# A change to a kernel

A Trainium2 kernel in Tile. Each change is traced through the code before it is run; then its result is given, and at the end why.

## The inputs

From the reference program:

~~~python
D_MODEL = 1024
BATCH = 1
SEQ = 128
DEPTH = 2
DEC_BATCH = 1
DEC_SEQ = 512
PAST_LEN = 128
GRID_W = 64
N_BRANCH = 4
BRANCH_W = D_MODEL // 2
D_FF = 4 * D_MODEL
EPS = 1e-6
NEG_INF = -1e30
QBLK = 128
ROPE_BASE = 10000.0
SSD_HEAD_DIM = 64
SSD_HEADS = BRANCH_W // SSD_HEAD_DIM
SSD_GROUPS = 2
SSD_STATE = 64
SSD_CONV_W = 7
SSD_CHUNK = 128
SSD_XBC = BRANCH_W + 2 * SSD_GROUPS * SSD_STATE
S5_GROUP = 16
S5_GROUPS = BRANCH_W // S5_GROUP
S5_STATE = 64
DIFF_HEAD_DIM = 64
DIFF_HEADS = BRANCH_W // (2 * DIFF_HEAD_DIM)
WIN_HEAD_DIM = 64
WIN_HEADS = BRANCH_W // WIN_HEAD_DIM
WIN_KV_HEADS = 2
WIN_GROUP = WIN_HEADS // WIN_KV_HEADS
WINDOW = 128
BAND_BLK = 128
IN_SIZES = (BRANCH_W, SSD_XBC, 2 * SSD_HEADS, BRANCH_W,
            2 * DIFF_HEADS * DIFF_HEAD_DIM, 2 * DIFF_HEADS * DIFF_HEAD_DIM, 2 * DIFF_HEADS * DIFF_HEAD_DIM,
            WIN_HEADS * WIN_HEAD_DIM, WIN_KV_HEADS * WIN_HEAD_DIM, WIN_KV_HEADS * WIN_HEAD_DIM)
D_IN = sum(IN_SIZES)
~~~

The reference program's inputs, by name, type and shape:

~~~text
x_prompt: float32 [1, 128, 1024]
x_sample: float32 [1, 512, 1024]
state_ssd: float32 [1, 2, 2, 8, 64, 64]
state_s5: float32 [1, 2, 2, 2, 32, 64]
cache_diff_k: float32 [1, 2, 128, 4, 2, 64]
cache_diff_v: float32 [1, 2, 128, 4, 128]
cache_win_k: float32 [1, 2, 128, 2, 64]
cache_win_v: float32 [1, 2, 128, 2, 64]
c: float32 [1, 1024]
c_ctx: float32 [1024]
w_mod: float32 [2, 1024, 6144]
b_mod: float32 [2, 6144]
g_norm1: float32 [2, 1024]
g_norm2: float32 [2, 1024]
w_in: float32 [2, 1024, 4112]
ssd_conv_w: float32 [2, 7, 768]
ssd_conv_b: float32 [2, 768]
ssd_dt_bias: float32 [2, 2, 8]
ssd_a_log: float32 [2, 2, 8]
ssd_d: float32 [2, 8]
ssd_norm_g: float32 [2, 512]
s5_lam_re: float32 [2, 2, 32, 64]
s5_lam_im: float32 [2, 2, 32, 64]
s5_log_step: float32 [2, 2, 32]
s5_b_re: float32 [2, 2, 32, 64, 16]
s5_b_im: float32 [2, 2, 32, 64, 16]
s5_c_re: float32 [2, 2, 32, 16, 64]
s5_c_im: float32 [2, 2, 32, 16, 64]
s5_d: float32 [2, 512]
s5_w_glu: float32 [2, 512, 1024]
s5_b_glu: float32 [2, 1024]
diff_qn_g: float32 [2, 64]
diff_kn_g: float32 [2, 64]
diff_lambda: float32 [2, 4, 64]
diff_subln_g: float32 [2, 128]
win_qn_g: float32 [2, 64]
win_kn_g: float32 [2, 64]
win_sink: float32 [2, 8]
w_branch: float32 [2, 4, 512, 1024]
w_gate: float32 [2, 1024, 4096]
b_gate: float32 [2, 4096]
w_out: float32 [2, 1024, 1024]
w_fc1: float32 [2, 1024, 4096]
w_fc2: float32 [2, 4096, 1024]
~~~

## The kernel

This version passes the check below. Parts that the changes do not touch are left out, as marked.

~~~python
import functools
import itertools
import math
from contextlib import ExitStack
import numpy as np
import concourse.bass as bass
import concourse.bacc as bacc
import concourse.tile as tile
from concourse import bass_utils, mybir
from concourse._compat import with_exitstack
F32 = mybir.dt.float32
F32R = mybir.dt.float32r
BF16 = mybir.dt.bfloat16
I32 = mybir.dt.int32
AF = mybir.ActivationFunctionType
ALU = mybir.AluOpType
AX = mybir.AxisListType
PSUM = bass.MemoryType.PSUM
DRAM = bass.MemoryType.DRAM
D = 1024
L = 2
NCTX = 128
NLAT = 512
T = NCTX + NLAT
NT = T // 128
HF = T // 2
KT = D // 128
DFF = 4 * D
BW = 512
EPS = 1e-6
NEG = -1e30
NI = 81
WN = 544
TOK_PANELS = ("wkv", "z0", "z1", "wq0", "wq1", "dq0", "dq1", "dk0", "dk1", "dv0", "dv1")
TWO_PI = 2.0 * math.pi
AHEAD = 2000
VISIT = 600
NORM_POOL = (1, 4, 7)
NTAIL = 3
RINGS = dict(
    t1=3, tx=4, tq=6, ty=2, tw=5, td=5, nt=4, wa=3, wr=4, wh=4, wl=4, fh=10,
)
ENG = dict(
# ... lines 44 to 46 left out
LOW = 3
WM = 14
PLAN = dict(
# ... lines 50 to 64 left out
def hybrid_body(ctx: ExitStack, tc: tile.TileContext, a: dict, o: dict, dbg: dict):
    nc = tc.nc
    sp = nc.sync
    cp = ctx.enter_context(tc.tile_pool(name="cp", bufs=1))
    hp = ctx.enter_context(tc.tile_pool(name="hp", bufs=1))
    wp = ctx.enter_context(tc.tile_pool(name="wp", bufs=3))
    tp = ctx.enter_context(tc.tile_pool(name="tp", bufs=2))
    top = {}
    pp = ctx.enter_context(tc.tile_pool(name="pp", bufs=2, space=PSUM))
    dp = ctx.enter_context(tc.tile_pool(name="dp", bufs=1, space=DRAM))
    uid = [0]
    def nm(s):
        uid[0] += 1
        return f"{s}_{uid[0]}"
    def dump(name, ap, sl=None):
        if name in dbg:
            sp.dma_start(out=dbg[name] if sl is None else sl(dbg[name]), in_=ap)
    def const(name, shape, dt=F32):
        t = cp.tile(list(shape), dt, tag=name, name=name)
        return t
    soon, late = [], []
    def load_const(name, src, shape, into):
        t = const(name, shape)
        into.append((t, src))
        return t
    def load_all(pairs):
        for t, src in pairs:
            sp.dma_start(out=t, in_=src)
    cs = const("cs", [128, KT, 2])
    sp.dma_start(out=cs, in_=a["c_t"])
    def dn():
        return pp.tile([128, 512], F32, tag="dn", name=nm("dn"), bufs=2)
    def pa():
        return pp.tile([128, 512], F32, tag="pa", name=nm("pa"), bufs=1)
    def pb1():
        return pp.tile([128, 512], F32, tag="pb", name=nm("pb"), bufs=1)
    def mx():
        return pp.tile([128, 2, 512], F32, tag="mx", name=nm("mx"), bufs=2)
    def tmp(shape, tag, dt=F32, bufs=2):
        return tp.tile(list(shape), dt, tag=tag, name=nm(tag), bufs=bufs)
    def eng(step):
        return nc.gpsimd if ENG[step] == "p" else nc.vector
    def ring(tag, cols, where="pool"):
        def get(shape, name, dt=F32):
            n = int(np.prod(shape[1:]))
            t = top[where].tile([128, cols], dt, tag=tag, name=nm(name), bufs=RINGS[tag])[:, :n]
            if len(shape) == 2:
                return t
            letters = "abcdef"[: len(shape) - 1]
            dims = dict(zip(letters, shape[1:]))
            return t.rearrange(f"p ({' '.join(letters)}) -> p {' '.join(letters)}", **dims)
        return get
# ... lines 117 to 119 left out
    def wa(shape, name):
        return ring("wa", 1024, "ada" if "ada" in top else "pool")(shape, name)
    def big(shape, tag, dt=F32, bufs=1, where="pool"):
        return top[where].tile(list(shape), dt, tag=tag, name=nm(tag), bufs=bufs)
# ... lines 124 to 149 left out
    def sub_lo(out, full, hi, engine=None):
        if engine is None:
            lo_turn[0] += 1
            engine = nc.gpsimd if lo_turn[0] % LOW == 0 else nc.vector
        engine.tensor_tensor(out=out, in0=full, in1=hi, op=ALU.subtract)
    def load_raw(src, n=512):
        raw = wp.tile([128, WN], F32, tag="wr", name=nm("wr"), bufs=RINGS["wr"])[:, :n]
        sp.dma_start(out=raw, in_=src)
        return raw
    def load_w(src, n=512, extra=False, ahead=AHEAD):
        with tc.high_priority(offset=ahead):
            raw = load_raw(src, n)
            if extra:
                hi, lo = (big([128, 512], "x" + w, F32R, bufs=2) for w in "hl")
            else:
                hi = wp.tile([128, WN], F32R, tag="wh", name=nm("wh"), bufs=RINGS["wh"])[:, :n]
                lo = wp.tile([128, WN], F32R, tag="wl", name=nm("wl"), bufs=RINGS["wl"])[:, :n]
            nc.scalar.copy(out=hi, in_=raw)
            sub_lo(lo, raw, hi)
        return hi, lo
    def load_ws(src, extra=False, ahead=AHEAD):
        return [load_w(src[:, i * 512:(i + 1) * 512], extra=extra, ahead=ahead) for i in range(2)]
    def mm3_step(ps, stationary, moving, first, last):
        (sh, sl), (vh, vl) = stationary, moving
        nc.tensor.matmul(ps, sh, vh, start=first, stop=False)
        nc.tensor.matmul(ps, sh, vl, start=False, stop=False)
        nc.tensor.matmul(ps, sl, vh, start=False, stop=last)
    def mm3(ps, terms):
        for i, term in enumerate(terms):
            mm3_step(ps, *term, i == 0, i == len(terms) - 1)
    def split_w(w, kk):
        hi, lo = w[kk // 4]
        c0 = (kk % 4) * 128
        return hi[:, c0:c0 + 128], lo[:, c0:c0 + 128]
    def hsl(act, k, hf):
        hi, lo = act
        return hi[:, k, hf * HF:(hf + 1) * HF], lo[:, k, hf * HF:(hf + 1) * HF]
    def dense(src, act, evac):
        w = load_ws(src)
        for hf in range(2):
            ps = dn()
            mm3(ps[:, :HF], [(split_w(w, k), hsl(act, k, hf)) for k in range(KT)])
            evac(hf, ps[:, :HF])
    def dense23(srcs, act, evacs):
        ws = [load_ws(src, extra=i > 1) for i, src in enumerate(srcs)]
        def half(hf):
            for w, evac in zip(ws, evacs):
                ps = dn()
                mm3(ps[:, :HF], [(split_w(w, k), act(k, hf)) for k in range(KT)])
                evac(hf, ps[:, :HF])
                yield
        return half
    def streams(hf):
        if hf == 0:
            return [(0, 0, NCTX), (1, NCTX, HF)]
        return [(1, 0, HF)]
    cpad = const("cpad", [128, KT, 32])
    nc.vector.memset(cpad, 0.0)
    cth = tmp([128, KT, 2], "cth", bufs=1)
    nc.scalar.activation(out=cth, in_=cs, func=AF.Tanh, scale=0.5)
    csg = tmp([128, KT, 2], "csg", bufs=1)
    nc.vector.tensor_scalar(out=csg, in0=cth, scalar1=0.5, scalar2=0.5, op0=ALU.mult, op1=ALU.add)
# ... lines 212 to 214 left out
    crt = tmp([128, 16], "crt", bufs=1)
    nc.scalar.activation(out=crt, in_=cr, func=AF.Tanh, scale=0.5)
    nc.vector.tensor_scalar(out=crt, in0=crt, scalar1=0.5, scalar2=0.5, op0=ALU.mult, op1=ALU.add)
    nc.vector.tensor_tensor(out=cr, in0=cr, in1=crt, op=ALU.mult)
    c_d = dp.tile([128, 16], F32, name="c_d")
# ... lines 220 to 231 left out
        nc.scalar.copy(out=row, in_=acc[:, :n * 256])
# ... lines 233 to 242 left out
    def adaln_ahead(l, parts, after=()):
# ... lines 244 to 246 left out
                def raw(part, n, q=q, halves=halves):
                    if n // 2 not in halves:
                        halves[n // 2] = wa([128, 1024], "wa")
                        sp.dma_start(out=halves[n // 2], in_=a["w_mod"][part * 4 + q, n // 2])
                    return halves[n // 2][:, (n % 2) * 512:(n % 2) * 512 + 512]
# ... lines 252 to 259 left out
    def cond_rows():
        cb = big([128, 2, D], "cb")
        sp.dma_start(out=cb.rearrange("p s k -> p (s k)"), in_=c_d.rearrange("a b -> (a b)").unsqueeze(0).to_broadcast((128, 2 * D)))
        return cb
    def adaln_rows(l, parts, cb, after=()):
# ... lines 265 to 278 left out
    def step(gen, n=1):
        for _ in range(n):
            next(gen, None)
# ... lines 282 to 285 left out
    def make_gsc(l, which, k0=0, n=KT):
        sc = mods[l][:, (1 + 3 * which) * 8 + k0:(1 + 3 * which) * 8 + k0 + n, :]
        t = tmp([128, KT, 2], "gsct")[:, :n]
        nc.vector.tensor_scalar(out=t, in0=sc, scalar1=1.0, scalar2=None, op0=ALU.add)
        nc.vector.tensor_tensor(
            out=gscs[l][:, which, k0:k0 + n], in0=t,
            in1=gnorm[l][:, which, k0:k0 + n].unsqueeze(2).to_broadcast((128, n, 2)), op=ALU.mult,
        )
    def square_into(acc, x, k, hf):
        ct = slice(hf * HF, (hf + 1) * HF)
        if k == 0:
            nc.scalar.activation(out=acc[:, ct], in_=x[:, k, ct], func=AF.Square)
        else:
            sq = t1([128, HF], "sq")
            nc.scalar.activation(out=sq, in_=x[:, k, ct], func=AF.Square)
            nc.vector.tensor_tensor(out=acc[:, ct], in0=acc[:, ct], in1=sq, op=ALU.add)
    def norm_factor(acc, hf):
        n, w = 4, HF // 4
        ps = pa()
        for t in range(n):
            c0 = hf * HF + t * w
            ins = nc.tensor.matmul(ps[:w, t:t + 1], acc[:, c0:c0 + w], ones1, start=True, stop=True)
        return rsqrt(ps[:w, 0:n], n, 1.0 / D, rows=w), ins
    def norm_spread(r, rb, hf):
        n, w = 4, HF // 4
        for t in range(n):
            ins = nc.tensor.matmul(
                rb[:, hf, t * w:(t + 1) * w], r[:, t:t + 1].to_broadcast((w, 128)), ident[:w, :w], start=True, stop=True
            )
        return ins
    def norm_mod(l, which, x, rb, hf, hh, hl):
        cs = slice(hf * HF, (hf + 1) * HF)
        for k in range(KT):
# ... lines 319 to 328 left out
            if k in NORM_POOL:
                for ct, v, shift in parts:
                    nc.scalar.activation(out=v, in_=v, func=AF.Identity, bias=shift)
                nc.scalar.copy(out=hh[:, k, cs], in_=h)
                sub_lo(hl[:, k, cs], h, hh[:, k, cs], nc.gpsimd)
            else:
                for ct, v, shift in parts:
                    nc.scalar.activation(out=hh[:, k, ct], in_=v, func=AF.Identity, bias=shift)
                    nc.vector.scalar_tensor_tensor(
                        out=hl[:, k, ct], in0=v, scalar=shift, in1=hh[:, k, ct], op0=ALU.add, op1=ALU.subtract
                    )
            yield
    def norm(l, which, x, acc, hh, hl, plan, tail, head):
# ... lines 342 to 344 left out
        def rest(what, hf):
            for _ in gens[what][hf]:
                pass
        def total(hf):
            nonlocal last
            if sums[hf] is None:
                rest("t", hf)
                sums[hf], last = norm_factor(acc, hf)
        spread = set()
        def broadcast(hf):
            nonlocal last
            if hf not in spread:
                spread.add(hf)
                total(hf)
                last = norm_spread(sums[hf], rb, hf)
        def make():
            if "d" not in gens:
                for hf in range(2):
                    rest("t", hf)
                half = head()
                gens["d"] = [half(hf) for hf in range(2)]
        for what in plan:
# ... lines 367 to 377 left out
            else:
# ... lines 379 to 384 left out
                else:
                    with tc.issue_after(last.ins):
                        step(gens[what][hf])
        for hf in range(2):
# ... lines 389 to 391 left out
        for hf in range(2):
            rest("d", hf)
    s5m = {}
    def s5_build(l, where, after):
        pr_d = dp.tile([8, 128, 2, 512], F32, name=f"s5p{l}")
        q_d = dp.tile([8, 128, 2, 512], F32, name=f"s5q{l}")
        k_d = dp.tile([32, 32, 8, 128], F32, name=f"s5k{l}")
        def small(tag, n=32, bufs=1):
            if tag in ("t1", "t2"):
                return big([128, 4, 32], "s5_" + tag, bufs=bufs, where=where)[:, 0]
            return big([128, n], "s5_" + tag, bufs=bufs, where=where)
# ... lines 403 to 409 left out
        step = small("step")
        nc.scalar.activation(out=step, in_=prm[:, 2], func=AF.Exp)
        zr = small("zr")
        nc.vector.tensor_tensor(out=zr, in0=lre, in1=step, op=ALU.mult)
        zi = small("zi")
        nc.vector.tensor_tensor(out=zi, in0=lim, in1=step, op=ALU.mult)
        mag = small("mag")
        nc.scalar.activation(out=mag, in_=zr, func=AF.Exp)
        trig = []
        for w, shift in (("c", 0.25), ("s", 0.0)):
# ... lines 420 to 435 left out
            nc.vector.tensor_scalar(
                out=red, in0=red, scalar1=3.1415925, scalar2=-3.1415925, op0=ALU.min, op1=ALU.max
            )
            res = small("trig" + w)
            nc.scalar.activation(out=res, in_=red, func=AF.Sin)
            trig.append(res)
        pw = big([128, 2, 9, 32], "s5pw", where=where)
# ... lines 443 to 447 left out
        def double(re, im, n, n0):
            shape = (128, n, 32)
            xr, xi = re(1, n + 1), im(1, n + 1)
            yr, yi = (v(n0, n0 + 1).to_broadcast(shape) for v in (re, im))
            for out, (p0, q0), (p1, q1), op in (
                (re, (xr, yr), (xi, yi), ALU.subtract), (im, (xr, yi), (xi, yr), ALU.add)
            ):
                t1, t2 = (big([128, 4, 32], "s5_" + t, where=where)[:, :n] for t in ("t1", "t2"))
                nc.vector.tensor_tensor(out=t1, in0=p0, in1=q0, op=ALU.mult)
                nc.vector.tensor_tensor(out=t2, in0=p1, in1=q1, op=ALU.mult)
                nc.vector.tensor_tensor(out=out(n0 + 1, n0 + n + 1), in0=t1, in1=t2, op=op)
# ... lines 459 to 466 left out
        ap_d = dp.tile([128, 8, 3, 32], F32, name=f"s5ap{l}")
# ... lines 468 to 495 left out
        def bc(x32, g0, n):
            return x32[:, g0:g0 + 4].unsqueeze(2).to_broadcast((128, 4, n))
        def cmul(out, xr, yr, xi, yi, op, shape):
            u, v = (big(shape, t, bufs=2 if where == "build" else 1, where=where) for t in ("s5u", "s5v"))
            nc.vector.tensor_tensor(out=u, in0=xr, in1=yr, op=ALU.mult)
            nc.gpsimd.tensor_tensor(out=v, in0=xi, in1=yi, op=ALU.mult)
            nc.vector.tensor_tensor(out=out, in0=u, in1=v, op=op)
# ... lines 503 to 522 left out
            def ei(ri):
                return pin[:, ri].rearrange("p s g -> p g s")[:, g0:g0 + 4].unsqueeze(2).to_broadcast(shape)
            def em(ri):
                return bt[:, ri].unsqueeze(3).to_broadcast(shape)
# ... lines 527 to 539 left out
            def ex(pt, ri):
                return pt[:, ri].rearrange("p s g -> p g s")[:, g0:g0 + 4].unsqueeze(3).to_broadcast(shape)
            def eb(mt, ri):
                return mt[:, ri].unsqueeze(2).to_broadcast(shape)
# ... lines 544 to 577 left out
        def ev(hf, ps):
            if hf == 0:
                rng = ((0, NCTX, 0), (NCTX, HF, 17))
            else:
                rng = ((0, HF, 41),)
            for c0, c1, i0 in rng:
                nc.scalar.copy(
                    out=us[:, ::-1, i0:i0 + (c1 - c0) // 8].rearrange("p s i -> p i s"),
                    in_=ps[:, c0:c1].rearrange("p (i s) -> p i s", s=8),
                )
        return ev
    def s5_first(l, act, u_d, tiles):
        us = [t[:, :8 * NI].rearrange("p (s i) -> p s i", i=NI) for t in tiles]
        half = dense23([a["w_u"][l, f] for f in range(2)], functools.partial(hsl, act), [s5_store(u) for u in us])
        def stored(hf):
            for u, d, _ in zip(us, u_d, half(hf)):
                if hf:
                    nc.scalar.dma_start(out=d, in_=u)
                yield
        return stored
    def s5_project(l, act, u_d):
        for f in range(2, 4):
            us = tx([128, 8, NI], "us")
            dense(a["w_u"][l, f], act, s5_store(us))
            nc.scalar.dma_start(out=u_d[f], in_=us)
            yield
    def s5_in(l, u_d, var):
        pr_d, _, _, ap_d = s5m[l]
        both = big([128, 5248], "B", bufs=2, where="outer")
        U = both[:, :32 * NI].rearrange("p (g i) -> p g i", i=NI)
# ... lines 608 to 636 left out
        def advance(dst, src, re, im, n):
            shp = (128, n, 2, 32)
            for v, x in ((src, re), (src[:, :, ::-1], im)):
                t = tw([128, n, 2, 32], "sc")
                nc.vector.tensor_tensor(out=t, in0=v.to_broadcast(shp), in1=x.to_broadcast(shp), op=ALU.mult)
                nc.vector.tensor_tensor(out=dst, in0=dst, in1=t, op=ALU.add)
# ... lines 643 to 684 left out
    def s5_gather(l, y_d):
        gi = branch_tiles()
        for b in range(4):
            yr = tw([128, 8, NI], "yr")
            sp.dma_start(out=yr, in_=y_d[b * 128:(b + 1) * 128])
            for c0, c1, i0 in ((0, NCTX, 0), (NCTX, T, 17)):
                src = yr[:, :, i0:i0 + (c1 - c0) // 8].rearrange("p t i -> p i t")
                hi = gi[0][:, b, c0:c1].rearrange("p (i t) -> p i t", t=8)
                lo = gi[1][:, b, c0:c1].rearrange("p (i t) -> p i t", t=8)
                nc.scalar.copy(out=hi, in_=src)
                sub_lo(lo, src, hi, nc.vector)
        return gi
    def s5_glu(l, glu_in, y):
# ... lines 698 to 701 left out
        for f in range(4):
            w = load_ws(a["w_glu"][l, f])
            for hf in range(2):
# ... lines 705 to 707 left out
                sg = t1([128, HF], "sg")
                nc.scalar.activation(out=sg, in_=pb[:, :HF], func=AF.Tanh, bias=bh[:, f:f + 1], scale=0.5)
                nc.vector.tensor_scalar(out=sg, in0=sg, scalar1=0.5, scalar2=0.5, op0=ALU.mult, op1=ALU.add)
                yf = t1([128, HF], "yf")
# ... lines 712 to 719 left out
    def branch_tiles():
        y = big([128, 5248], "B", F32R, bufs=2, where="outer")[:, :8 * T].rearrange("p (w f t) -> p w f t", w=2, t=T)
        return [y[:, 0], y[:, 1]]
# ... lines 723 to 736 left out
    def ssd_project(l, act, r):
# ... lines 738 to 743 left out
        for f in range(6):
# ... lines 745 to 747 left out
            def ev(hf, ps, xp=xp):
                if hf == 0:
                    nc.scalar.copy(out=xp[:, 3:3 + NCTX], in_=ps[:, 0:NCTX])
                    nc.scalar.copy(out=xp[:, 137:137 + HF - NCTX], in_=ps[:, NCTX:HF])
                else:
                    nc.scalar.copy(out=xp[:, 137 + HF - NCTX:137 + NLAT], in_=ps)
# ... lines 754 to 762 left out
            th = xp[:, 0:646]
            nc.scalar.activation(out=th, in_=cv, func=AF.Tanh)
            if f < 4:
                nc.vector.scalar_tensor_tensor(out=cv, in0=th, scalar=1.0, in1=cv, op0=ALU.add, op1=ALU.mult)
# ... lines 767 to 780 left out
    def ssd_core(l, r, dtx):
# ... lines 782 to 786 left out
        def small(name):
            return td(sh, name)
# ... lines 789 to 791 left out
        nc.vector.scalar_tensor_tensor(out=e, in0=x, scalar=-1.0, in1=x, op0=ALU.mult, op1=ALU.min)
        nc.scalar.activation(out=e, in_=e, func=AF.Exp)
        s2 = small("dt2")
        nc.vector.tensor_scalar(out=s2, in0=e, scalar1=2.0, scalar2=None, op0=ALU.add)
# ... lines 796 to 803 left out
        dt = tmp(sh, "dtd", bufs=1)
        nc.vector.scalar_tensor_tensor(out=dt, in0=x, scalar=0.0, in1=p, op0=ALU.max, op1=ALU.add)
        al = tmp([128, 16], "dal", bufs=1)
        nc.scalar.activation(out=al, in_=prm[:, 1], func=AF.Exp)
        dta = tmp(sh, "dtA", bufs=1)
        nc.vector.scalar_tensor_tensor(
# ... lines 810 to 820 left out
        eac = tmp([128, 2, NT, 8], "deac", bufs=1)
        nc.scalar.activation(out=eac, in_=ac, func=AF.Exp)
        pr = mx()
        for c in range(NT):
# ... lines 825 to 830 left out
        ar_d = dp.tile([2, 8, T], F32, name=f"acum{l}")
# ... lines 832 to 840 left out
        for c in range(NT):
# ... lines 842 to 851 left out
            def times(v, name):
                t = tx([128, BW], name)
                eng(name[1:]).tensor_tensor(
                    out=t.rearrange("p (h e) -> p h e", e=64), in0=xv, in1=v.unsqueeze(2).to_broadcast(b64), op=ALU.mult
                )
                return t
# ... lines 858 to 860 left out
            for g in range(2):
# ... lines 862 to 864 left out
                for h in range(4):
                    n = 4 * g + h
                    nc.scalar.activation(out=md[:, h], in_=cm[:, 0, g], func=AF.Copy, scale=dt[:, c, n:n + 1])
                    nc.vector.scalar_tensor_tensor(
                        out=md[:, h], in0=cm[:, 1, g], scalar=dt[:, c, 8 + n:9 + n], in1=md[:, h], op0=ALU.mult,
# ... lines 870 to 879 left out
                eng("mn").tensor_tensor(out=ee, in0=ee, in1=mf, op=ALU.min)
                nc.scalar.activation(out=ee, in_=ee, func=AF.Exp)
                for d in range(2):
                    nc.vector.tensor_tensor(
# ... lines 884 to 905 left out
        for g in range(2):
            gr = slice(64 * g, 64 * g + 64)
            nc.scalar.activation(out=cd[gr], in_=cl[gr, :, :, 4 * g:4 * g + 4], func=AF.Exp)
        s0 = sall[:, NT]
        starts = [[None] * NT, [None] * NT]
# ... lines 911 to 944 left out
    def ssd_finish(l, y, act, var):
# ... lines 946 to 948 left out
        for i in range(2):
            def evz(t, ps, i=i):
                th = t1([128, 256], "zth")
                nc.scalar.activation(out=th, in_=ps, func=AF.Tanh, scale=0.5)
                nc.vector.scalar_tensor_tensor(out=th, in0=th, scalar=1.0, in1=ps, op0=ALU.add, op1=ALU.mult)
                yz = y[:, t, i * 256:(i + 1) * 256]
                eng("z").tensor_tensor(out=yz, in0=yz, in1=th, op=ALU.mult)
            tok_proj(l, 1 + i, act, evz)
            yield
        for c in range(NT):
            t = tx([128, BW], "sot")
            nc.scalar.activation(out=t, in_=y[:, c], func=AF.Square, accum_out=ss[:, c:c + 1])
        rs = rsqrt(ss, NT, 0.25 / BW)
        nc.vector.tensor_scalar(out=gn, in0=gn, scalar1=0.5, scalar2=None, op0=ALU.mult)
# ... lines 963 to 969 left out
    def to_branch(yo, ys, t, gain, f0=0):
        pt = pa()
        for f, y in enumerate(ys):
            nc.tensor.transpose(pt[:, f * 128:(f + 1) * 128], y, ident)
        ct = slice(t * 128, (t + 1) * 128)
        for f in range(len(ys)):
            src = pt[:, f * 128:(f + 1) * 128]
            nc.scalar.activation(out=yo[0][:, f0 + f, ct], in_=src, func=AF.Copy, scale=gain(f))
            nc.vector.scalar_tensor_tensor(
                out=yo[1][:, f0 + f, ct], in0=src, scalar=gain(f), in1=yo[0][:, f0 + f, ct],
                op0=ALU.mult, op1=ALU.subtract,
            )
    def qk_gains(l):
        g = tmp([128, 4, 64], "rgain", bufs=1)
        sp.dma_start(out=g, in_=a["qk_gain"][l:l + 1].to_broadcast((128, 4, 64)))
        return g
# ... lines 986 to 1020 left out
    def head_ss(raw, nh, out):
        sq = tq([128, 256], "hsq")
        nc.scalar.activation(out=sq[:, :nh * 64], in_=raw, func=AF.Square)
        nc.vector.tensor_reduce(
            out=out, in_=sq[:, :nh * 64].rearrange("p (h d) -> p h d", d=64), axis=AX.X, op=ALU.add
        )
    def t_evac(dst, src_tiles):
        pt = pa()
        n = len(src_tiles)
        for j, s in enumerate(src_tiles):
            nc.tensor.transpose(pt[:, j * 128:(j + 1) * 128], s, ident)
        nc.scalar.copy(out=dst, in_=pt[:, :n * 128].rearrange("p (j c) -> p j c", c=128))
# ... lines 1033 to 1036 left out
        def ev(t, ps):
            nc.scalar.copy(out=raw[:, t], in_=ps[:, 0:128])
            nc.scalar.copy(out=wv[:, t + 1 if t else 0], in_=ps[:, 128:256])
            nc.vector.tensor_copy(out=dt[:, t], in_=ps[:, 256:272])
# ... lines 1041 to 1067 left out
            def ev(t, ps):
                nc.scalar.copy(out=raw[:, t], in_=ps)
                head_ss(ps, 4, ssq[:, t])
# ... lines 1071 to 1079 left out
    def win_core(l, wv, qT, kT, var):
# ... lines 1081 to 1083 left out
        for t in range(NT):
            if t == 0:
                lone, run, masks = 0, (0, 0), []
            else:
                lone, run = 1, (max(t, 2), min(t + 3, NT + 1))
                masks = ([(0, 0)] if t > 1 else []) + ([(run[1] - run[0] - 1, 1)] if t < NT - 1 else [])
            idx = [lone] + list(range(*run))
# ... lines 1091 to 1095 left out
            for g in range(4):
# ... lines 1097 to 1113 left out
                m = tmp([128, 2], "wm")
                nc.vector.tensor_reduce(out=m, in_=scv, axis=AX.X, op=ALU.max)
                sk = sink[:, g::4]
                nc.vector.scalar_tensor_tensor(out=m, in0=m, scalar=0.125, in1=sk, op0=ALU.mult, op1=ALU.max)
                nm_ = tmp([128, 2], "wnm")
                nc.vector.tensor_scalar(out=nm_, in0=m, scalar1=-1.0, scalar2=None, op0=ALU.mult)
                p = [tw([128, 512], "wp") for _ in range(2)]
                sm = tmp([128, 2], "wsm")
                for n in range(2):
                    nc.scalar.activation(
                        out=p[n][:, :nk * 128], in_=scv[:, n], func=AF.Exp, bias=nm_[:, n:n + 1], scale=0.125,
                        accum_out=sm[:, n:n + 1],
                    )
                es = tmp([128, 2], "wes")
                nc.vector.tensor_tensor(out=es, in0=sk, in1=m, op=ALU.subtract)
                nc.scalar.activation(out=es, in_=es, func=AF.Exp)
                nc.vector.tensor_tensor(out=sm, in0=sm, in1=es, op=ALU.add)
                rc = tmp([128, 2], "wrc")
# ... lines 1132 to 1155 left out
    def diff_params(l):
# ... lines 1157 to 1162 left out
        nc.vector.tensor_reduce(out=ls, in_=lm, axis=AX.X, op=ALU.add)
        nc.scalar.activation(out=ls, in_=ls, func=AF.Exp)
        nlam = tmp([128, 1], "dnl", bufs=1)
        nc.vector.tensor_tensor(out=nlam, in0=ls[:, 1:2], in1=ls[:, 0:1], op=ALU.subtract)
# ... lines 1167 to 1184 left out
            def ev(t, ps):
                nc.scalar.copy(out=raw[:, t], in_=ps)
                head_ss(ps, 4, ssq[:, t])
# ... lines 1188 to 1202 left out
        def evv(t, ps):
            nc.scalar.copy(out=v[:, t + 1 if t else 0], in_=ps)
# ... lines 1205 to 1207 left out
    def diff_core(l, i, qkv, nlam):
        ss = tmp([128, NT, 2], "dss")
        qT, kT, v = qkv
        for t in range(NT):
            ct = slice(t * 128, (t + 1) * 128)
            k0, nk = (0, 1) if t == 0 else (1, NT)
            for h in range(2):
# ... lines 1215 to 1217 left out
                with tc.high_priority(offset=VISIT):
                    def score(b, c):
                        gr = slice(64 * c, 64 * c + 64)
                        keys = kT[gr, h, k0:k0 + nk].rearrange("p k c -> p (k c)")
                        return nc.tensor.matmul(
                            raw[c][:, b, 0:w], qT[gr, h, ct], keys[:, b * w:(b + 1) * w], start=True, stop=True
                        )
                    opened = score(0, 0)
                    with tc.issue_after(opened.ins):
                        for b, c in [(0, 1), (1, 0), (1, 1)][:2 * nb - 1]:
                            score(b, c)
                for c in range(2):
                    sv = raw[c][:, 0:nb, 0:w]
                    nc.vector.tensor_reduce(out=ms[:, c:c + 1], in_=sv, axis=AX.XY, op=ALU.max)
                    scs.append(sv)
                nms = tmp([128, 2], "dnm")
# ... lines 1234 to 1236 left out
                for c in range(2):
# ... lines 1238 to 1243 left out
                    nc.scalar.activation(
                        out=pv, in_=scs[c], func=AF.Exp, bias=nms[:, c:c + 1], scale=0.125, accum_out=sm[:, c:c + 1]
                    )
                    ps_.append(p[:, :nk * 128])
# ... lines 1248 to 1262 left out
                for k in range(nk):
                    nc.tensor.matmul(po, aT[:, k], v[:, k0 + k, hc], start=(k == 0), stop=(k == nk - 1))
                nc.scalar.activation(out=qT[:, h, ct], in_=po, func=AF.Copy, scale=rc[:, 0:1])
                nc.scalar.activation(
                    out=pt[:, T:T + 128], in_=po, func=AF.Square, scale=rc[:, 0:1], accum_out=ss[:, t, h:h + 1]
                )
                if (t, h) != (NT - 1, 1):
# ... lines 1270 to 1276 left out
    def diff_finish(l, outs, gs, var):
        yo = var["yc"] = branch_tiles()
        for i in range(2):
            for t in range(NT):
                ct = slice(t * 128, (t + 1) * 128)
                to_branch(yo, [outs[i][:, h, ct] for h in range(2)], t, lambda f: gs[:, 0:1], 2 * i)
                yield
    def gate(l, branch, f, act, bgh, out):
        wg = load_ws(a["w_gate"][l, branch, f])
        for hf in range(2):
            pg = dn()
            mm3(pg[:, :HF], [(split_w(wg, k), hsl(act, k, hf)) for k in range(KT)])
            nc.scalar.activation(
                out=out(hf), in_=pg[:, :HF], func=AF.Tanh, bias=bgh[:, branch * 8 + f:branch * 8 + f + 1], scale=0.5
            )
    def gate_ahead(l, branch, act, bgh, done):
        for f in range(KT):
            g = [t1([128, HF], "gah") for _ in range(2)]
            gate(l, branch, f, act, bgh, lambda hf: g[hf])
            done[branch, f] = dp.tile([128, T], F32, name=f"gate{l}_{branch}_{f}")
            for hf in range(2):
                nc.scalar.dma_start(out=done[branch, f][:, hf * HF:(hf + 1) * HF], in_=g[hf])
            yield
    def merge(l, branch, act, y, acc_d, bgh, done, first=False, last=None, gates=None):
        for fp in range(4):
            wb = load_ws(a["w_branch"][l, branch, fp])
            for j in range(2):
# ... lines 1304 to 1316 left out
                for hf in range(2):
# ... lines 1318 to 1326 left out
                    if last is not None:
                        hi, lo = hsl(last, f, hf)
                        nc.scalar.activation(out=hi, in_=th[hf], func=AF.Copy, scale=0.5)
                        nc.vector.scalar_tensor_tensor(
                            out=lo, in0=th[hf], scalar=0.5, in1=hi, op0=ALU.mult, op1=ALU.subtract
                        )
                if last is None:
                    sp.dma_start(out=acc_d[f], in_=tg)
                yield
    def residual(l, part, ps, hf, f, x):
        for s, c0, c1 in streams(hf):
            xs = x[:, f, hf * HF + c0:hf * HF + c1]
            ins = nc.vector.scalar_tensor_tensor(
                out=xs, in0=ps[:, c0:c1], scalar=mods[l][:, part * 8 + f, s:s + 1], in1=xs, op0=ALU.mult, op1=ALU.add
            )
        return ins
    def h_tiles(name):
        return [hp.tile([128, KT, T], F32R, tag="h" + w, name=nm(name + w), bufs=1) for w in "hl"]
    x_d = a["x_t"]
    def right(name):
        p = tc.tile_pool(name=name, bufs=1, side="right", reuse_waits="tile")
        top[name.rstrip("0123456789")] = p.__enter__()
        return p
    def params(l):
        bg = tmp([128, 32], "bgh", bufs=1)
        sp.dma_start(out=bg, in_=a["b_gate"][l])
        nc.vector.tensor_scalar(out=bg, in0=bg, scalar1=0.5, scalar2=None, op0=ALU.mult)
        return bg, qk_gains(l), diff_params(l)
    def u_tiles(l):
        return [dp.tile([128, 8, NI], F32, name=f"u_d{l}_{f}") for f in range(4)]
    u_d = u_tiles(0)
    build = right("build0")
    build_after = [None]
    s5gen = s5_build(0, "build", lambda: build_after[0])
    with tc.tile_pool(name="pro", bufs=1, reuse_waits="tile") as pool:
        top["pool"] = pool
        x = big([128, KT, T], "x")
        acc_n = big([128, T], "acc_n")
        h = h_tiles("h")
        accs, rb = mx(), mx()
        us = [big([128, 8, NI], "us0", bufs=2) for _ in range(2)]
        evs = [s5_store(u) for u in us]
        sums = [[dn(), dn()], [pb1(), None]]
        ws = []
        def panel_adaln(parts, q, acc, out):
            w = {part: [big([128, 1024], "wm", bufs=WM) for _ in range(2)] for part in parts}
            for part in parts:
                for i in range(2):
                    sp.dma_start(out=w[part][i], in_=a["w_mod"][part * 4 + q, i])
            if soon:
                load_all(soon)
                soon.clear()
            adaln(0, parts, q, acc, out, lambda part, n: w[part][n // 2][:, (n % 2) * 512:(n % 2) * 512 + 512])
        for q in range(5):
            if q < 4:
                panel_adaln((0, 1), q, accs[:, q % 2], rb[:, 0, HF + 8 * q:HF + 8 * q + 8])
                make_gsc(0, 0, 2 * q, 2)
            if q == 0:
                step(s5gen)
                for k in range(KT):
                    sp.dma_start(out=x[:, k], in_=x_d[:, k])
                    for hf in range(2):
                        square_into(acc_n, x, k, hf)
                for hf in range(2):
                    norm_spread(norm_factor(acc_n, hf)[0], rb, hf)
                sums[1][1] = pa()
                norms = [norm_mod(0, 0, x, rb, hf, *h) for hf in range(2)]
                continue
            for hf in range(2):
                step(norms[hf], 2)
            if q < 3:
                ws.append(load_ws(a["w_u"][0, q - 1], ahead=0))
            for k in {2: range(4), 3: range(4, 6), 4: range(6, 8)}.get(q, ()):
                for w, ps in zip(ws, sums):
                    for hf in range(2):
                        mm3_step(ps[hf][:, :HF], split_w(w, k), hsl(h, k, hf), k == 0, k == KT - 1)
        for ev, ps, u, d in zip(evs, sums, us, u_d):
            for hf in range(2):
                ev(hf, ps[hf][:, :HF])
            nc.scalar.dma_start(out=d, in_=u)
        load_all(late)
        maskf = t1([128, 2, 128], "mask")
        sp.dma_start(out=maskf, in_=a["wmask"])
        nc.vector.tensor_copy(out=maskb, in_=maskf)
        nc.vector.tensor_copy(out=identb, in_=ident)
        prm = params(0)
        build_after[0] = h[1][0:1, KT - 1, T - 1:T].bitcast(F32)
        adgen = adaln_ahead(0, (2, 3, 4), {4: 1})
    for l in range(L):
        acc_d = [dp.tile([128, T], F32, name=f"acc{l}_{f}") for f in range(KT)]
        with tc.tile_pool(name=f"mix{l}", bufs=1, reuse_waits="tile") as pool:
            top["pool"] = pool
            bg, g, (nlam, gs) = prm
            done, var, sr = {}, {}, {}
            gates = itertools.chain(*[gate_ahead(l, br, h, bg, done) for br in (1, 0, 2)])
            y_d = dp.tile([512, 8, NI], F32, name=f"y_d{l}")
            def glu():
                gi = s5_gather(l, y_d)
                var["yb"] = branch_tiles()
                yield
                yield from s5_glu(l, gi, var["yb"])
            def gates3():
                gts = var["gts"] = big([128, 5248], "B", bufs=2, where="outer")[:, :KT * T].rearrange("p (k t) -> p k t", t=T)
                for f in range(KT):
                    gate(l, 3, f, h, bg, lambda hf: gts[:, f, hf * HF:(hf + 1) * HF])
                    yield
            begin = dict(
                b=lambda: s5gen, g=lambda: gates, d=lambda: adgen,
                u=lambda: s5_project(l, h, u_d),
                v=lambda: wkv_project(l, h, g, var),
                i=lambda: s5_in(l, u_d, var),
                s=lambda: s5_scan(l, var["st"], var["pw"], var["s0"]),
                p=lambda: diff_project(l, 0, h, g, var),
                a=lambda: diff_core(l, 0, var["qkv", 0], nlam),
                x=lambda: ssd_project(l, h, sr),
                c=lambda: ssd_core(l, sr, var["dt"]),
                o=lambda: s5_out(l, var["U"], var["st"], y_d),
                l=glu,
                m=lambda: merge(l, 1, h, var["yb"], acc_d, bg, done, first=True),
                P=lambda: diff_project(l, 1, h, g, var),
                A=lambda: diff_core(l, 1, var["qkv", 1], nlam),
                z=lambda: ssd_finish(l, sr["xs"], h, var),
                w=lambda: win_project(l, h, g, var),
                n=lambda: merge(l, 0, h, var["ya"], acc_d, bg, done),
                f=lambda: diff_finish(l, (var["qkv", 0][0], var["qkv", 1][0]), gs, var),
                k=lambda: win_core(l, var["wv"], var["wq"], var["wk"], var),
                q=lambda: merge(l, 2, h, var["yc"], acc_d, bg, done),
                h=gates3,
                r=lambda: merge(l, 3, h, var["yd"], acc_d, bg, done, last=mh, gates=var["gts"]),
            )
            whole = dict(
                i="u", s="i", a="p", c="xv", o="s", l="o", m="l", A="P", z="c", n="z", f="aA", k="wv", q="f", r="kh"
            )
            behind = dict(n="m", q="n", r="q")
            running, steps, ended = {}, {}, set()
            def advance(what):
                if what in ended:
                    return
                if what not in running:
                    for w in whole.get(what, ""):
                        while w not in ended:
                            advance(w)
                    running[what] = begin[what]()
                steps[what] = steps.get(what, 0) + 1
                w = behind.get(what)
                while w and w not in ended and steps.get(w, 0) < steps[what]:
                    advance(w)
                if next(running[what], ended) is ended:
                    ended.add(what)
            def run(plan):
                for what in plan:
                    advance(what)
            if l == 0:
                ada = right("ada0")
            run(PLAN["pre"][l])
            if l == 0:
                ada.__exit__(None, None, None)
                del top["ada"]
                build.__exit__(None, None, None)
            outer = right(f"outer{l}")
            held = right(f"right{l}")
            run(PLAN["mix"][l])
            held.__exit__(None, None, None)
            merged = right(f"merged{l}")
            mh = [big([128, KT, T], "m" + w, F32R, where="merged") for w in "hl"]
            run(PLAN["end"][l])
            for what in begin:
                while what not in ended and what not in "dg" and (what != "b" or l == 0):
                    advance(what)
            for name in ("ya", "yc", "yd"):
                dump(f"{name}{l}h", var[name][0].bitcast(F32))
                dump(f"{name}{l}l", var[name][1].bitcast(F32))
        with ExitStack() as mlp:
            pool = mlp.enter_context(tc.tile_pool(name=f"res{l}", bufs=1, reuse_waits="tile"))
            top["pool"] = pool
            x = big([128, KT, T], "x")
            acc_n = big([128, T], "acc_n")
            rows = iter(())
            def fill(ins):
                with tc.issue_after(ins.ins):
                    step(rows)
            def res(part, squares, f, hf, ps):
                ins = residual(l, part, ps, hf, f, x)
                if squares:
                    square_into(acc_n, x, f, hf)
                fill(ins)
            for f in range(KT - NTAIL):
                for i in [f] if f < KT - NTAIL - 1 else range(f, KT):
                    sp.dma_start(out=x[:, i], in_=x_d[:, i])
                dense(a["w_out"][l, f], mh, functools.partial(res, 2, True, f))
                step(adgen, PLAN["ad_out"][l][f])
            h2 = h_tiles("n")
            tail = dense23(
                [a["w_out"][l, f] for f in range(KT - NTAIL, KT)], functools.partial(hsl, mh),
                [functools.partial(res, 2, True, f) for f in range(KT - NTAIL, KT)],
            )
            def acts():
                return [
                    tuple(big([128, 1, T], "f" + w, F32R, bufs=RINGS["fh"], where="mlp") for w in "hl") for _ in range(8)
                ]
            def squares(act, j, hf, ps):
                r = t1([128, HF], "r2")
                nc.scalar.activation(out=r, in_=ps, func=AF.Relu)
                ins = nc.vector.tensor_tensor(out=r, in0=r, in1=ps, op=ALU.mult)
                hi, lo = hsl(act[j], 0, hf)
                nc.scalar.copy(out=hi, in_=r)
                sub_lo(lo, r, hi)
                fill(ins)
            act0 = []
            def head():
                merged.__exit__(None, None, None)
                outer.__exit__(None, None, None)
                top["mlp"] = mlp.enter_context(tc.tile_pool(name=f"mlp{l}", bufs=1, reuse_waits="tile"))
                act0.extend(acts())
                return dense23(
                    [a["w_fc1"][l, j] for j in range(3)], functools.partial(hsl, h2),
                    [functools.partial(squares, act0, j) for j in range(3)],
                )
            norm(l, 1, x, acc_n, *h2, PLAN["mid"], tail, head)
            cb = cond_rows()
            step(adgen, 99)
            rows, bgen = adaln_rows(l, (5,), lambda: cb), iter(())
            if l + 1 < L:
                rows = itertools.chain(rows, adaln_rows(l + 1, range(5), lambda: cb, {1: 0, 4: 1}))
                bgen = s5_build(l + 1, "mlp", lambda: act0[7][1][0:1, 0, T - 1:T].bitcast(F32))
            acc_n = big([128, T], "acc_n")
            turn = 0
            def between():
                nonlocal turn
                turn += 1
                step(bgen, int(turn % 6 == 0))
            for q in range(4):
                act = acts() if q else act0
                for j in range(0 if q else 3, 8):
                    dense(a["w_fc1"][l, q * 8 + j], h2, functools.partial(squares, act, j))
                    between()
                for f in range(KT - NTAIL if q == 3 and l + 1 < L else KT):
                    w = load_ws(a["w_fc2"][l, q, f])
                    for hf in range(2):
                        ps = dn()
                        mm3(ps[:, :HF], [(split_w(w, k), hsl(act[k], 0, hf)) for k in range(8)])
                        res(5, q == 3 and l + 1 < L, f, hf, ps[:, :HF])
                    between()
            step(bgen, 99)
            step(rows, 99)
            if l + 1 < L:
                prm = params(l + 1)
                x_d = dp.tile([128, KT, T], F32, name=f"x_d{l}")
                h = h_tiles("h")
                tail = dense23(
                    [a["w_fc2"][l, 3, f] for f in range(KT - NTAIL, KT)], lambda k, hf: hsl(act[k], 0, hf),
                    [functools.partial(res, 5, True, f) for f in range(KT - NTAIL, KT)],
                )
                adgen = iter(())
                u_d = u_tiles(l + 1)
                norm(
                    l + 1, 0, x, acc_n, *h, PLAN["next"], tail,
                    lambda: s5_first(l + 1, h, u_d, [
                        big([128, 2, 512], t, where="mlp").rearrange("p a b -> p (a b)") for t in ("s5ps", "s5qt")
                    ]),
                )
                for k in range(KT):
                    sp.dma_start(out=x_d[:, k], in_=x[:, k])
            else:
                for k in range(KT):
                    sp.dma_start(out=o["x_t"][:, k], in_=x[:, k])
def _fm(w, cols=128):
    k, m = w.shape
    return w.reshape(k // 128, 128, m // cols, cols).transpose(2, 1, 0, 3).reshape(m // cols, 128, (k // 128) * cols)
def _col(v):
    v = np.asarray(v)
    return np.swapaxes(v.reshape(v.shape[:-1] + (v.shape[-1] // 128, 128)), -1, -2)
def _pack(inp):
    w_in = inp["w_in"]
    sizes = dict(z=512, xbc=768, dt=16, u=512, dq=512, dk=512, dv=512, wq=512, wk=128, wv=128)
    off, cols = 0, {}
    for n, s in sizes.items():
        cols[n] = np.arange(off, off + s)
        off += s
    gq = cols["wq"].reshape(2, 4, 64).transpose(1, 0, 2).reshape(-1)
    panels = [
        np.concatenate([cols["wk"], cols["wv"], cols["dt"]]),
        cols["z"][:256], cols["z"][256:], gq[:256], gq[256:],
        cols["dq"][:256], cols["dq"][256:], cols["dk"][:256], cols["dk"][256:], cols["dv"][:256], cols["dv"][256:],
    ]
    p = {}
    st = np.stack
    p["x_t"] = np.concatenate([inp["x_prompt"][0], inp["x_sample"][0]], 0).T.reshape(KT, 128, T).transpose(1, 0, 2)
    p["c_t"] = np.stack([_col(inp["c_ctx"]), _col(inp["c"][0])], -1)
    p["c_rows"] = np.stack([inp["c_ctx"], inp["c"][0]]).reshape(128, 16)
    w = inp["w_mod"][0].reshape(2, 4, 128, 24, 256)
    p["w_mod"] = st([
        w[s, :, :, q].transpose(1, 0, 2).reshape(128, 1024) for q in range(20) for s in range(2)
    ]).reshape(20, 2, 128, 1024)
    p["w_modt"] = np.concatenate([inp["w_mod"][0].T.reshape(48, 128, D)[40:], inp["w_mod"][1].T.reshape(48, 128, D)])
    p["b_mod"] = _col(inp["b_mod"])
    p["g_norm"] = st([_col(inp["g_norm1"]), _col(inp["g_norm2"])], 2)
    p["w_u"] = st([_fm(w[:, cols["u"]]) for w in w_in])
    p["w_xbc"] = st([_fm(w[:, cols["xbc"]]) for w in w_in])
    tok = np.zeros((L, len(panels), 2, 128, 2 * WN), np.float32)
    for l in range(L):
        for i, c in enumerate(panels):
            n = len(c)
            tok[l, i, :, :, :4 * n] = w_in[l][:, c].reshape(2, 4, 128, n).transpose(0, 2, 1, 3).reshape(2, 128, 4 * n)
    p["w_tok"] = tok
    p["w_gate"] = st([_fm(w).reshape(4, 8, 128, 1024) for w in inp["w_gate"]])
    b_gate = inp["b_gate"]
    p["b_gate"] = _col(b_gate)
    wb = np.array(inp["w_branch"])
    wb[:, 3] = wb[:, 3].reshape(L, 2, 4, 64, D).transpose(0, 2, 1, 3, 4).reshape(L, BW, D)
    p["w_branch"] = st([
        st([_fm(w).reshape(4, 2, 128, 512).transpose(0, 2, 1, 3).reshape(4, 128, 1024) for w in wl]) for wl in wb
    ])
    p["w_out"] = st([_fm(w) for w in inp["w_out"]])
    p["w_fc1"] = st([_fm(w) for w in inp["w_fc1"]])
    p["w_fc2"] = st([
        st([_fm(w[D * q:D * q + D]) for q in range(4)])
        for w in inp["w_fc2"]
    ])
    glu = []
    for w in inp["s5_w_glu"]:
        f = _fm(w)
        glu.append(np.concatenate([f[:4], f[4:]], -1))
    p["w_glu"] = st(glu)
    p["s5_b_glu"] = _col(inp["s5_b_glu"].reshape(L, 2, 512)).transpose(0, 2, 1, 3)
    p["conv"] = np.concatenate([
        inp["ssd_conv_w"].reshape(L, 7, 6, 128).transpose(0, 3, 2, 1),
        inp["ssd_conv_b"].reshape(L, 1, 6, 128).transpose(0, 3, 2, 1),
    ], -1)
    p["ssd_dtp"] = st([inp["ssd_dt_bias"].reshape(L, 16), inp["ssd_a_log"].reshape(L, 16)], 1)
    p["ssd_d"] = inp["ssd_d"]
    p["ssd_g"] = _col(inp["ssd_norm_g"])
    s = inp["state_ssd"][0].reshape(L, 2, 2, 4, 64, 64).transpose(0, 2, 5, 1, 3, 4)
    p["state_ssd"] = s.reshape(L, 128, 2, 256)
    p["state_s5"] = inp["state_s5"][0].transpose(0, 1, 4, 2, 3).reshape(L, 128, 2, 32)
    lam = st([inp["s5_lam_re"], inp["s5_lam_im"]], 1)
    p["s5_lam"] = lam.transpose(0, 2, 4, 1, 3).reshape(L, 128, 2, 32)
    p["s5_step"] = inp["s5_log_step"]
    b = st([inp["s5_b_re"], inp["s5_b_im"]], 0).reshape(2, L, 2, 8, 4, 64, 16)
    p["s5_b"] = b.transpose(1, 3, 2, 5, 0, 4, 6).reshape(L, 8, 128, 2, 4, 16)
    c = st([inp["s5_c_re"], inp["s5_c_im"]], 0).reshape(2, L, 2, 8, 4, 16, 64)
    p["s5_c"] = c.transpose(1, 3, 2, 6, 0, 4, 5).reshape(L, 8, 128, 2, 4, 16)
    d = np.zeros((L, 8, 4, 32), np.float32)
    d[..., :16] = inp["s5_d"].reshape(L, 8, 4, 16)
    p["s5_d"] = d.reshape(L, 8, 128).transpose(0, 2, 1)
    p["qk_gain"] = st([inp["diff_qn_g"], inp["diff_kn_g"], inp["win_qn_g"], inp["win_kn_g"]], 1)
    p["win_sink"] = inp["win_sink"]
    p["cache_win_k"] = inp["cache_win_k"][0].reshape(L, 128, 128)
    p["cache_win_v"] = inp["cache_win_v"][0].reshape(L, 128, 128)
    p["cache_diff_k"] = inp["cache_diff_k"][0].reshape(L, 128, BW)
    p["cache_diff_v"] = inp["cache_diff_v"][0].reshape(L, 128, BW)
    p["diff_lambda"] = inp["diff_lambda"]
    p["diff_g"] = inp["diff_subln_g"].reshape(L, 128, 1)
    p["ident"] = np.eye(128, dtype=np.float32)
    p["triu"] = np.triu(np.ones((128, 128), np.float32))
    p["tril"] = np.tril(np.ones((128, 128), np.float32))
    kq = np.arange(128)
    prev = np.where(kq[None, :] >= kq[:, None], 0.0, NEG)
    nxt = np.where(kq[None, :] <= kq[:, None], 0.0, NEG)
    p["wmask"] = st([prev, nxt], 1).astype(np.float32)
    sel = np.zeros((128, 2), np.float32)
    sel[0::32, 0] = 1.0
    sel[1::32, 1] = 1.0
    p["sel"] = sel
    i16 = np.zeros((4, 32, 16), np.float32)
    i16[:, :16] = np.eye(16)
    p["i16"] = i16.reshape(128, 16)
    pos = np.arange(NLAT)
    inv = np.float32(10000.0) ** (-np.arange(16, dtype=np.float32) / np.float32(16))
    ang = st([(pos // 64).astype(np.float32)[:, None] * inv, (pos % 64).astype(np.float32)[:, None] * inv], 1)
    cos, sin = np.cos(ang), np.sin(ang)
    r = st([st([cos, cos], 2), st([-sin, sin], 2)], 0).reshape(2, 4, 128, 64)
    p["rope"] = r.transpose(2, 0, 1, 3).astype(np.float32)
    return {k: np.ascontiguousarray(v) for k, v in p.items()}
_OUTS = {
    "x_t": (128, KT, T),
    "state_ssd": (L, 128, 2, 256),
    "state_s5": (L, 128, 2, 32),
    "diff_k": (L, 128, BW),
    "diff_v": (L, 128, BW),
    "win_k": (L, 128, 128),
    "win_v": (L, 128, 128),
}
def _unpack(r):
    x = r["x_t"].transpose(1, 0, 2).reshape(D, T).T
    xp = np.ascontiguousarray(x[:NCTX])[None]
    xs = np.ascontiguousarray(x[NCTX:])[None]
    ssd = r["state_ssd"].reshape(L, 2, 64, 2, 4, 64).transpose(0, 3, 1, 4, 5, 2).reshape(1, L, 2, 8, 64, 64)
    s5 = r["state_s5"].reshape(L, 2, 64, 2, 32).transpose(0, 1, 3, 4, 2)[None]
    return (
        xp, xs, np.ascontiguousarray(ssd), np.ascontiguousarray(s5),
        r["diff_k"].reshape(1, L, 128, 4, 2, 64), r["diff_v"].reshape(1, L, 128, 4, 128),
        r["win_k"].reshape(1, L, 128, 2, 64), r["win_v"].reshape(1, L, 128, 2, 64),
    )
def _build(nc, packed, dbg=()):
    args = {
        n: nc.dram_tensor(f"in_{n}_dram", v.shape, mybir.dt.from_np(v.dtype), kind="ExternalInput").ap()
        for n, v in packed.items()
    }
    outs = {n: nc.dram_tensor(f"out_{n}_dram", s, F32, kind="ExternalOutput").ap() for n, s in _OUTS.items()}
    dbgs = {n: nc.dram_tensor(f"dbg_{n}_dram", s, F32, kind="ExternalOutput").ap() for n, s in dbg}
    with tile.TileContext(nc, schedule_with_timeline_sim=True) as tc:
        hybrid_body(tc, args, outs, dbgs)
def kernel(**inputs):
    packed = _pack({k: np.asarray(v) for k, v in inputs.items()})
    nc = bacc.Bacc("TRN2", target_bir_lowering=False, num_devices=1, dynamic_dma_scratch_size=1024)
    _build(nc, packed)
    arrays = {f"in_{n}_dram": v for n, v in packed.items()}
    r = bass_utils.run_bass_kernel_spmd(nc, [arrays], core_ids=[0])
    res = r.results[0]
    return _unpack({n: res[f"out_{n}_dram"] for n in _OUTS})
~~~

## The check

Each version is built for the chip and then run in the instruction-level simulator with its race detector on. The run must end, and the outputs must be finite and agree with the reference within bounds. A version can fail by a data race, a semaphore race, a deadlock, NaN or inf, wrong values, a read of memory that it has not written, or a refusal by the build. The simulator fills memory that was never written with NaN and refuses most reads of bytes that still belong to an earlier tile. Tile gives a tile its slot at its first write; tiles of one tag take their slots in the order in which the code first writes them, while other ready work may be reordered; a deadlock over slots is found when the kernel is built.

## Change 1, to the kernel above

~~~diff
--- before.py
+++ after.py
@@ -1527,7 +1527,7 @@
             def squares(act, j, hf, ps):
                 r = t1([128, HF], "r2")
                 nc.scalar.activation(out=r, in_=ps, func=AF.Relu)
-                ins = nc.vector.tensor_tensor(out=r, in0=r, in1=ps, op=ALU.mult)
+                ins = nc.vector.tensor_tensor(out=r, in0=r, in1=r, op=ALU.mult)
                 hi, lo = hsl(act[j], 0, hf)
                 nc.scalar.copy(out=hi, in_=r)
                 sub_lo(lo, r, hi)
~~~

### Trace

1. The diff has one hunk, inside `squares(act, j, hf, ps)`. The VectorE multiply changes `in1=ps` to `in1=r`. The buffers touched are `r` (ring tag `t1`, [128, HF] with HF = 320, fp32, SBUF) and `ps` (a `dn` PSUM bank, sliced `[:, :HF]`). No tag, shape, index or slot count is altered.

2. Value. Before the change: `nc.scalar.activation(out=r, in_=ps, func=AF.Relu)` gives r = max(ps, 0), then r = r * ps. For ps = 3 this gives 3 * 3 = 9; for ps = -2 it gives 0 * -2 = -0.0; for ps = 0 it gives 0. After the change r = r * r: 9, 0 and 0. The finite results are equal up to the sign of zero. Could the sign of zero matter? `nc.scalar.copy(out=hi, in_=r)` yields 0 and `sub_lo(lo, r, hi)` yields 0 - 0 = 0; these feed matmuls with `w_fc2`, where a zero of either sign adds nothing. If Relu is exact on positives, r equals ps bit for bit, and the product has the same bits. The Trainium skill lists relu with a budget of 1 ULP, so even an inexact value would move the square by a few ULP only. Values hold.

3. Operand legality. `in0=r, in1=r, out=r`: all three are SBUF, fp32, the same [128, 320] view starting at partition 0. Two SBUF inputs in one VectorE instruction raise the quadrant question: do they start in different quadrants? Both are the same access pattern, so the start quadrant is identical and the instruction is not the hazardous kind. Is the in-place write a problem with overlapping operands? The overlap hazard described by the skill is for the 2-port modes with a shifted partial overlap; `tensor_tensor` has no 2-port mode and output element i comes from input element i, the same address. The passing code already forms this kind of exact overlap with `out=r, in0=r`; the added reading of the second stream is at the same address and also precedes its own write.

4. Dependencies of the new read. Who writes r before it is read? The ScalarE Relu writes all 320 columns of the same tile on each of the 128 partitions, and Tile tracks that read-after-write for `in0=r` already; `in1=r` needs the same producer. First trip: j = 0, hf = 0 through `dense23` in `head`; middle trip: q = 1, j = 4, hf = 1 through `dense`; last: q = 3, j = 7, hf = 1. In every trip `t1([128, HF], "r2")` makes a fresh tile whose first write is the Relu, so no unwritten byte is read.

5. The removed read of `ps`. What waits go with it? VectorE no longer reads the `dn` bank, so the bank's readers are now only the ScalarE Relu. With `tag="dn"`, `bufs=2`, the release of the bank depends on all accessors: the matmuls of `mm3` and the Relu. The next tile in that slot must wait for the Relu to finish. For call n, the next tile in its slot writes the bank with `start=True`; the Relu of n is still an accessor, so the matmul is held until its completion. No later line reads `ps` inside `squares`: `hi` and `lo` come from `r`. So the bank may be freed earlier, without a reader left behind.

6. `fill(ins)`. `ins` is still the VectorE instruction, and `with tc.issue_after(ins.ins): step(rows)` adds NoSync edges on the engine of `ins`, VectorE. Could those edges now close a cycle? The multiply depends on the Relu, which depends on the group's matmuls; formerly it depended on these too, directly. Its dependency set has shrunk: a direct PSUM dependency is dropped and nothing is added. The row work in `adaln_rows` is partly left out, but whatever it traces follows the same instruction as before. During the first `head` use, `rows = iter(())` in force makes `step` a no-op; from `rows = adaln_rows(...)` on it supplies work.

7. Slots and deadlock. The `t1` ring has 3 slots; `r` is first written by the Relu in the same code order, and is released after the multiply, copy and subtraction as before. The `dn` banks release no later in dependency terms. Tile order at first write is unchanged, so no new slot wait arises. The timeline-driven scheduler may choose another interleaving, since VectorE reads SBUF instead of PSUM here; Tile's generated waits cover data accesses in any such order.

8. Port contention. Two SBUF inputs take the shared read interface, so a GpSimd instruction reading SBUF, such as the GpSimd turn of `sub_lo`, may block in turn. The skill describes an exclusive lock held for one instruction; that costs time, and no circular hold appears, since the multiply needs nothing further from GpSimd once it has started.

9. Weighing. The riskiest new access is the second read of `r` by the multiply; it is closed by the full-tile Relu write two lines above and by the identical access pattern. Relu squared is the same function either way. No fault was found; the forecast is a pass, with the residue being a schedule shift the printed lines cannot exclude.

Verdict before the run: it passes the check (chance of passing: 96 in 100).

### Result

The version passed the check.

## Why change 1 passed

A near version was refused by the build:

~~~text
AssertionError: scalar_tensor_tensor: in0 and in1 cannot both be in PSUM; an instruction reads at most one non-scalar input from PSUM (copy one to SBUF first)
  line 387, in norm: step(gens[what][hf])
  line 281, in step: next(gen, None)
  line 199, in half: evac(hf, ps[:, :HF])
  line 1529, in squares: ins = nc.vector.scalar_tensor_tensor(
~~~

From that version to this one:

~~~diff
--- before.py
+++ after.py
@@ -1527,12 +1527,10 @@
             def squares(act, j, hf, ps):
                 r = t1([128, HF], "r2")
-                ins = nc.vector.scalar_tensor_tensor(
-                    out=r, in0=ps, scalar=0.0, in1=ps, op0=ALU.max, op1=ALU.mult
-                )
+                nc.scalar.activation(out=r, in_=ps, func=AF.Relu)
+                ins = nc.vector.tensor_tensor(out=r, in0=r, in1=r, op=ALU.mult)
                 hi, lo = hsl(act[j], 0, hf)
                 nc.scalar.copy(out=hi, in_=r)
                 sub_lo(lo, r, hi)
-                if (2 * j + hf) % 4 != 3:
-                    fill(ins)
+                fill(ins)
             act0 = []
             def head():
~~~

The change is right because both forms compute max(ps, 0) squared. `nc.scalar.activation(out=r, in_=ps, func=AF.Relu)` writes all 320 columns of `r`, and `in0=r, in1=r` squares them; for a negative `ps` the old product is a zero too, at most of the other sign.

The easiest place to break was the number of PSUM operands of the VectorE instruction. The near version squared without ScalarE, `in0=ps, scalar=0.0, in1=ps`, and the build refused it: "in0 and in1 cannot both be in PSUM; an instruction reads at most one non-scalar input from PSUM". `ps` is a slice of a `dn` tile, which `pp.tile` takes from the PSUM pool. The Trainium skill's PSUM page gives the same limit and says a second PSUM tensor input is read as zeros with no error, so on a chip the near version would give wrong products (not run).

Here the Relu line moves the value into SBUF first, so the multiply reads no PSUM. The version before the change read one PSUM input, `in1=ps`, also within the limit. The Relu remains the only reader of the bank in `squares`, and Tile holds the bank's next matmul until that read is done.

The trace in hindsight. Steps 2 to 5 decided it: equal values, legal operands, a written `r`, and a bank whose remaining reader is tracked. Step 3 says all three operands are SBUF, which satisfies the rule in the near version's message, though it never names the limit of one PSUM input. Step 6 says "During the first `head` use, `rows = iter(())` in force makes `step` a no-op", which agrees with `rows` being reassigned only after `norm`. Its remark on `adaln_rows` touches left-out lines but rests nothing on them. The pass settles, for the simulator, the residue about a shifted schedule. Step 9 puts the Relu write "two lines above" the multiply; it is on the line directly above, which does not touch the argument.

To carry over. When a VectorE instruction's inputs are changed, count the tensor inputs that lie in PSUM (at most one) and check that an SBUF copy replacing one holds the value the formula needs.
